# A change to a kernel

A Trainium2 kernel in raw Bass. Each change is traced through the code before it is run; then its result is given, and at the end why.

## The inputs

From the reference program:

~~~python
D_MODEL = 1024
BATCH = 1
SEQ = 128
DEPTH = 2
DEC_BATCH = 1
DEC_SEQ = 512
PAST_LEN = 128
GRID_W = 64
ROPE_THETA = 10000.0
EPS = 1e-6
Q_BLOCK = 128
N_BRANCH = 4
BRANCH_W = D_MODEL // 4
GDN_HEADS = 4
GDN_DK = BRANCH_W // GDN_HEADS
GDN_DV = BRANCH_W // GDN_HEADS
GDN_CHUNK = 64
CONV_K = 5
DIFF_HEADS = 4
DIFF_DV = BRANCH_W // DIFF_HEADS
DIFF_DQK = DIFF_DV // 2
SGU_GROUPS = 4
SGU_DIM = BRANCH_W // SGU_GROUPS
SPATIAL_CHUNK = 128
GQA_HEADS = 4
GQA_KV_HEADS = 2
GQA_DH = BRANCH_W // GQA_HEADS
N_GROUPS = 4
EXPERTS_PER_GROUP = 4
N_EXPERTS = N_GROUPS * EXPERTS_PER_GROUP
TOP_K_INNER = 2
D_EXPERT = D_MODEL // 4
IN_COLS = sum(IN_WIDTHS)
kernel_name = 'hybrid_diffusion_prefix_trunk'
~~~

The reference program's inputs, by name, type and shape:

~~~text
x_prompt: float32 [1, 128, 1024]
x_sample: float32 [1, 512, 1024]
state_gdn: float32 [1, 2, 2, 4, 64, 64]
cache_diff_k: float32 [1, 2, 128, 4, 64]
cache_diff_v: float32 [1, 2, 128, 4, 64]
cache_gqa_k: float32 [1, 2, 128, 2, 64]
cache_gqa_v: float32 [1, 2, 128, 2, 64]
c: float32 [1, 1024]
c_ctx: float32 [1024]
ada_w: float32 [2, 1024, 6144]
ada_b: float32 [2, 6144]
norm1: float32 [2, 1024]
norm2: float32 [2, 1024]
w_in: float32 [2, 1024, 6928]
gdn_conv: float32 [2, 5, 768]
gdn_a_log: float32 [2, 2, 4]
gdn_dt_bias: float32 [2, 2, 4]
gdn_norm: float32 [2, 64]
diff_lambda: float32 [2, 4, 32]
diff_norm: float32 [2, 64]
sgu_norm: float32 [2, 256]
sgu_ws: float32 [2, 4, 128, 128]
sgu_b: float32 [2, 4, 128]
gqa_qnorm: float32 [2, 64]
gqa_knorm: float32 [2, 64]
w_branch: float32 [2, 4, 256, 1024]
w_out: float32 [2, 1024, 1024]
moe_wg: float32 [2, 1024, 4]
moe_bg: float32 [2, 4]
moe_we: float32 [2, 1024, 16]
moe_be: float32 [2, 16]
moe_w1: float32 [2, 16, 1024, 256]
moe_w3: float32 [2, 16, 1024, 256]
moe_w2: float32 [2, 16, 256, 1024]
final_norm: float32 [1024]
~~~

## The kernel

This version passes the check below. Parts that the changes do not touch are left out, as marked.

~~~python
import math
from contextlib import ExitStack
import numpy as np
import concourse.bass as bass
from concourse import mybir
F32 = mybir.dt.float32
I32 = mybir.dt.int32
ALU = mybir.AluOpType
ACT = mybir.ActivationFunctionType
AX = mybir.AxisListType
P = 128
D = 1024
KD = D // P
# ... lines 14 to 16 left out
NT = T // P
EPS = 1e-6
GRID_W = 64
H = 4
DK = 64
NQKV = 6
CONV = 5
CONV_IN = CTX + LAT + 4 * (CONV // 2)
CONV_OUT = CONV_IN - 2 * (CONV // 2)
QKV_COLS = NQKV * P
TOK_COLS = 2064
GATE_COL = QKV_COLS + TOK_COLS
# ... lines 29 to 31 left out
LEVELS = [1, 2, 4, 8, 16, 32, 64]
MASKED = -1e30
BIG = 1e30
def constants():
# ... lines 36 to 38 left out
    parts, at, where = [], 0, {}
# ... lines 40 to 60 left out
    row, col = (tok // GRID_W).astype(np.float32), (tok % GRID_W).astype(np.float32)
# ... lines 62 to 69 left out
    put("first", np.tile(4.0 - np.arange(4), (P, 1)))
# ... lines 71 to 78 left out
MODB = XT + KD * T
# ... lines 80 to 83 left out
OALL = QPRE + NQKV * CONV_IN
RING = OALL + NT * D
RING_WORDS = 12288
TMP = RING + RING_WORDS
ARENA = TMP + 2048
class Own:
    def __init__(self, eng, sem):
        self.eng, self.sem, self.n = eng, sem, {}
    def tell(self, ins, sem):
        self.n[sem.name] = self.n.get(sem.name, 0) + 1
        ins.then_inc(sem, 1)
# ... lines 95 to 100 stand in the diff
    with ctx:
        def sb(name, shape, dt=F32):
            return ctx.enter_context(nc.sbuf_tensor(name, shape, dt))
        h = sb("h", [P, NT, D])
        consts = sb("consts", [P, sum(w for _, w in where.values())])
        cond = sb("cond", [P, KD, 2])
        arena = sb("arena", [P, ARENA])
        small = sb("small", [P, 780])
# ... lines 109 to 114 left out
        psum = ctx.enter_context(nc.psum_tensor("psum", [P, 8, 512], F32))
# ... lines 116 to 121 left out
        def c_(name):
            at, w = where[name]
# ... lines 124 to 140 left out
        def bank(i, n=1):
            return psum[:, i:i + n, :].rearrange("p a b -> p (a b)")
        ident, ones = c_("ident"), c_("ones")
        levels = c_("levels").rearrange("p (s d i) -> p s d i", s=len(LEVELS), d=2)
# ... lines 145 to 162 left out
        def bc(v, shape, axis):
            return v.unsqueeze(axis).broadcast_to([P, *shape])
# ... lines 165 to 168 left out
        s = sems("pro", "loaded x_loaded cond_loaded zeroed sig cond_ready table own")
        S0 = s
        with nc.Block() as block:
# ... lines 172 to 187 left out
            def _(v):
# ... lines 189 to 193 left out
                v.wait_ge(S0["sig"], 1)
                cin = ar(0, 2, KD).rearrange("p s k -> p k s")
                sg = ar(2 * KD, 2, KD).rearrange("p s k -> p k s")
                own.tell(nc.vector.tensor_tensor(cond[:, :, :], cin, sg, ALU.mult), S0["cond_ready"])
            @block.scalar
            def _(act):
                act.wait_ge(S0["cond_loaded"], 32)
                nc.scalar.activation(ar(2 * KD, 2 * KD), ar(0, 2 * KD), ACT.Sigmoid).then_inc(S0["sig"], 1)
# ... lines 202 to 208 stand in the diff
                        "mx e comb rl pt_ps pt_done o_ps o_done wt_ps wt_done vn z_ps z_done lam_e lam ssd sstd "
                        "vss")
        M = sems("merge", "lg0 lg1 lg2 h_in wo g1 wa0 wa1 own_a own_v own_p tr_ps tr_done sig up_ps prod sum mt_ps mt_done "
                          "out_ps gprod")
        R = sems("route", "modb own_a own_v std xm xt_ps xt_done w_in lg_ps e_in e_out e2_in e2_out assign "
                          "rank_ps slots stored")
        X = sems("exp", "ids_in w0 w1 w2 w3 w4 own_v st0 st1 xt_ps xt_done h_ps sig hdn y_ps y_v g2 fused")
        def modulate_tiles(eng_v, own, S, tmp, A_, B_, want=None):
# ... lines 217 to 223 left out
        GW = 256
# ... lines 225 to 227 left out
        gout = h[:, 4, :].rearrange("p (s n) -> p s n", s=4)
        gate_xt = ar(XT, KD, T)
        def load_gate_weights(sp, sem, chunk):
            at = GATE_COL + chunk * GW
            sp.dma_start(gw[chunk % 2], a["w_in"][ds(l, 1), :, at:at + GW].rearrange("a (k p) n -> p (a k) n", p=P))\
              .then_inc(sem, 16)
        def move_gates(sp, S, first, items):
            for i in items:
                c, t = i // NT, i % NT
                if t == NT - 1 and first + c + 2 < 2 * GCHUNKS:
                    sp.wait_ge(S["gl_ps"], i + 1)
                    load_gate_weights(sp, S[f"gw{c % 2}"], first + c + 2)
                sp.wait_ge(S["gl_done"], i + 1)
                sp.dma_start(gate_rows[t, :, (first + c) * GW:(first + c + 1) * GW], gout[:, i % 3, :])\
                  .then_inc(S[f"gs{i % 3}"], 16)
        def gate_moves_done(sp, S, first):
            for j in range(3):
                sp.wait_ge(S[f"gs{j}"], 16 * ((GITEMS - j + 2) // 3))
            for j in range(2):
                n = len([c for c in range(GCHUNKS) if c % 2 == j and first + c + 2 < 2 * GCHUNKS])
                sp.wait_ge(S[f"gw{j}"], 16 * n)
        def gate_filler(pe, S, bank_of):
            issued = [0]
            def fill(n):
                for _ in range(n):
                    i, k = issued[0] // KD, issued[0] % KD
                    c, t = i // NT, i % NT
                    if k == 0:
                        if t == 0 and c >= 2:
                            pe.wait_ge(S[f"gw{c % 2}"], 16 * (c // 2))
                        before = [j for j in range(i) if bank_of(j) == bank_of(i)]
                        if before:
                            pe.wait_ge(S["gl_done"], before[-1] + 1)
                    ins = nc.tensor.matmul(psum[:, bank_of(i), 0:GW], gate_xt[:, k, t * P:(t + 1) * P], gw[c % 2][:, k, :],
                                           start=(k == 0), stop=(k == KD - 1))
                    if k == KD - 1:
                        ins.then_inc(S["gl_ps"], 1)
                    issued[0] += 1
            return fill
        def gate_evacuator(act, own, S, bank_of):
            copied = [0]
            def evac(n):
                for i in range(copied[0], n):
# ... lines 271 to 277 stand in the diff
        l = layer_loop.__enter__()
        rows = ar(PTOK, 6 * D)
        ada_b = ar(PTOK + 6 * D, 6 * D)
# ... lines 281 to 283 left out
        with nc.Block() as block:
# ... lines 285 to 315 left out
            def _(v):
                own = Own(v, A["own"])
                v.wait_ge(A["rows_in"], 48)
                for n in range(12):
                    v.wait_ge(A["mod_ps"], n + 1)
                    dst = rows[0:2, n * 512:(n + 1) * 512]
                    add = nc.vector.tensor_tensor(dst, psum[0:2, n % 2, :], ada_b[0:2, n * 512:(n + 1) * 512], ALU.add)
# ... lines 323 to 337 left out
        def load_modb(sp, sem, scale, shift):
            for j, (st, at) in enumerate(((0, scale), (1, scale), (0, shift), (1, shift))):
                sp.dma_start(modb[:, j, :], mod_rows[st, at * D:(at + 1) * D].partition_broadcast(P)).then_inc(sem, 16)
        with nc.Block() as block:
# ... lines 342 to 374 left out
            def _(pe):
# ... lines 376 to 384 left out
                for i, (n, kind, x0, x1, x2) in enumerate(items):
                    first = i == 0 or items[i - 1][0] != n
# ... lines 387 to 426 left out
        qkv = ar(MODB, NQKV, CONV_OUT)
        o_all = ar(OALL, NT, D)
        g0 = RING
        kvtok = ar(g0, NT, 512)
        dtm = ar(g0 + 2560, 2, H, P)
        mm_ = ar(g0 + 3584, 2, H, P)
        bt = ar(g0 + 4608, 2, H, P)
        bs = ar(g0 + 5632, 2, H, P)
        X_ = ar(g0 + 6656, 2, H, P)
        Xt = ar(g0 + 7680, 2, H, P)
        T_ = ar(g0 + 8704, 2, H, P)
        r_ = ar(g0 + 9728, 2, 256)
        y_ = ar(g0 + 10240, 2, 256)
        kd_ = ar(g0 + 10752, 2, 256)
        S_ = ar(g0 + 11264, 4, P)
        sig = ar(TMP, 2, CONV_OUT)
# ... lines 443 to 448 left out
        la = sm(260, NT, 8)
        gcols = sm(300, NT, 16)
        gbk = sm(380, NT, 16)
# ... lines 452 to 456 left out
        def pos(t):
            return 0 if t == 0 else 2 * (CONV // 2) + t * P
        def tiles_of(step):
            return (0, 0) if step == 0 else (step, NT - step)
# ... lines 461 to 466 left out
        def blocks(x, s):
            return x.rearrange("p (h b c) -> p h b c", h=H, c=LEVELS[s])
        with nc.Block() as block:
            @block.sync
            def _(sp):
# ... lines 472 to 474 left out
                                 allow_slow_non_contiguous=True).then_inc(G["conv_in"], 16)
                for dst, src in ((dtb, a["gdn_dt_bias"][ds(l, 1)].rearrange("a d h -> (a d h)")),
                                 (alog, a["gdn_a_log"][ds(l, 1)].rearrange("a d h -> (a d h)")),
# ... lines 478 to 484 stand in the diff
                        sp.dma_start(outs["state"][0, ds(l, 1), d, hf::2].rearrange("a c k v -> k (a c) v"), blocks)\
                          .then_inc(G["s_out"], 16)
                sp.wait_ge(G["s_out"], 64)
                for hf in range(2):
                    for d in range(2):
                        blocks = S_[hf * DK:(hf + 1) * DK, 2 * d:2 * d + 2, hf * DK:(hf + 1) * DK]
                        sp.dma_start(blocks, a["state_gdn"][0, ds(l, 1), d, hf::2].rearrange("a c k v -> k (a c) v"))\
# ... lines 492 to 496 left out
            def _(pe):
                fill = gate_filler(pe, G, gdn_gate_bank)
# ... lines 499 to 511 left out
                for t in range(NT):
                    if t >= 2:
                        pe.wait_ge(G["tr_done"], t - 1)
                    for c in range(4):
                        ins = nc.tensor.transpose(psum[:, 4 + t % 2, c * P:(c + 1) * P],
                                                  qkv[:, 2 + c, pos(t):pos(t) + P], ident)
                    ins.then_inc(G["tr_ps"], 1)
                pe.wait_ge(G["la"], 1)
                for t in range(NT):
                    for d in range(2):
                        nc.tensor.matmul(psum[:, 0, t * 16 + 4 * d:t * 16 + 4 * d + 4], c_(f"tri{d}"),
                                         la[:, t, 4 * d:4 * d + 4], start=True, stop=True)
                    ins = nc.tensor.matmul(psum[:, 0, t * 16 + 8:t * 16 + 16], ones, la[:, t, :], start=True, stop=True)
                ins.then_inc(G["gcol_ps"], 1)
# ... lines 526 to 557 stand in the diff
                                rhs = ident if s == 0 else X_[:, d, hh, :]
# ... lines 559 to 566 stand in the diff
                            pe.wait_ge(G["t_done"], (step * (nl - 1) + s - 1) * 2 + d + 1)
                            for hh in range(H):
                                o = hh * DK
                                if s < nl - 1:
                                    nc.tensor.matmul(psum[:, 2 + d, o:o + DK], Xt[:, d, hh, :],
                                                     half(T_[:, d, hh, :], s, d), start=True, stop=True)
                                o += 256
# ... lines 574 to 580 stand in the diff
                    for d, t in enumerate(tiles):
                        pe.wait_ge(G["xt_new"], (step * nl + nl - 1) * 2 + d + 1)
                        for c in range(2):
                            nc.tensor.matmul(psum[:, d, c * P:(c + 1) * P], qkv[:, 2 + c, pos(t):pos(t) + P],
                                             S_[:, 2 * d + c, :], start=True, stop=True)
                            ins = nc.tensor.matmul(psum[:, d, 256 + c * P:256 + (c + 1) * P],
# ... lines 587 to 603 stand in the diff
                        ins.then_inc(G["st_ps"], 1)
                        for hh in range(H):
# ... lines 606 to 612 stand in the diff
                evac = gate_evacuator(act, own, G, gdn_gate_bank)
                for c in range(NQKV):
                    act.wait_ge(G["conv"], c + 1)
                    if c >= 2:
                        act.wait_ge(G["silu"], c - 1)
                    own.tell(nc.scalar.activation(sig[:, c % 2, :], qkv[:, c, :], ACT.Sigmoid), G["sig"])
                    evac(c + 1)
                own.link(nc.scalar.activation(alog, alog, ACT.Exp))
# ... lines 621 to 631 left out
                own.link(nc.scalar.activation(abe, abx, ACT.Exp))
                own.tell(nc.scalar.activation(abe, abe, ACT.Ln, bias=one_col), G["ab_exp"])
                for t in range(NT):
                    act.wait_ge(G["tr_ps"], t + 1)
                    own.tell(nc.scalar.activation(kvtok[:, t, :], psum[:, 4 + t % 2, :], ACT.Copy), G["tr_done"])
                act.wait_ge(G["gcols"], 1)
                own.link(nc.scalar.activation(eg, gcols[:, :, 0:8], ACT.Exp))
# ... lines 639 to 661 stand in the diff
                own.tell(nc.scalar.activation(otmp, ptok[:, :, C_GATE:C_GATE + 256], ACT.Sigmoid), G["osig"])
            @block.vector
            def _(v):
                own = Own(v, G["own_v"])
# ... lines 666 to 684 left out
                v.wait_ge(G["ab_exp"], 1)
                own.link(vec.scalar_tensor_tensor(la, ab[:, :, 0:8], 0.0, abe[:, :, 0:8], ALU.max, ALU.add))
                own.link(vec.tensor_tensor(la, la, bc(alog, [NT, 8], 1), ALU.mult))
                own.tell(vec.tensor_scalar(la, la, -1.0, None, ALU.mult), G["la"])
                own.link(vec.scalar_tensor_tensor(abx[:, :, 8:16], ab[:, :, 8:16], 0.0, abe[:, :, 8:16],
                                                  ALU.min, ALU.subtract))
                v.wait_ge(G["gcol_ps"], 1)
                own.link(vec.tensor_copy(gcols, psum[:, 0, 0:NT * 16].rearrange("p (t x) -> p t x", t=NT)))
                own.link(vec.tensor_tensor(gbk[:, :, 0:8], gcols[:, :, 0:8], abx[:, :, 8:16], ALU.subtract))
# ... lines 694 to 736 stand in the diff
                        own.link(vec.tensor_tensor(hd(oq[:, d, :]), hd(psum[:, d, 256:512]), egb, ALU.mult))
                    for d, t in enumerate(tiles):
                        v.wait_ge(G["st_ps"], 2 * step + d + 1)
                        if step == 1 and d == 0:
                            v.wait_ge(G["s_in"], 64)
                        for c in range(2):
                            for hf in range(2):
                                q = slice(hf * DK, (hf + 1) * DK)
                                hh = 8 + 4 * d + 2 * c + hf
# ... lines 746 to 755 stand in the diff
                        own.tell(vec.tensor_tensor(o_all[:, t, 0:256], o_all[:, t, 0:256], oq[:, d, :], ALU.add),
                                 G["o_done"])
                oA = lambda t: hd(o_all[:, t, 0:256])
                v.wait_ge(G["osum"], 1)
                own.tell(vec.tensor_reduce(oss, otmp.rearrange("p t (h d) -> p (t h) d", h=H), AX.X, ALU.add),
# ... lines 761 to 771 left out
            def _(g):
                own = Own(g, G["own_p"])
                for c in range(NQKV):
                    g.wait_ge(G["sig"], c + 1)
                    own.tell(nc.gpsimd.tensor_tensor(qkv[:, c, :], qkv[:, c, :], sig[:, c % 2, :], ALU.mult), G["silu"])
                nl = len(LEVELS)
                g.wait_ge(G["tr_done"], NT)
                g.wait_ge(G["gexps"], 1)
                for step in range(NT):
                    tiles = tiles_of(step)
# ... lines 782 to 800 stand in the diff
        QK_COLS = T + P
        qk = ar(g0, 7, QK_COLS)
        vcb, vcd = ar(g0 + 5376, 256), ar(g0 + 5632, 128)
        kcb, kcd = ar(g0 + 5760, 256), ar(g0 + 6016, 128)
        E2 = [ar(g0 + 6144, 2, 640), ar(TMP, 2, 640)]
        PT = [ar(g0 + 7424, 5, P), ar(TMP + 1280, 5, P)]
# ... lines 807 to 823 left out
        mx, lsm, rl = sm(712, 2), sm(766, 2, 2), sm(740, 2, 4)
# ... lines 825 to 835 left out
        with nc.Block() as block:
            @block.sync
            def _(sp):
                clear(sp, "gdn")
                for dst, src in ((qg, a["gqa_qnorm"]), (kg, a["gqa_knorm"]), (dng, a["diff_norm"]), (sgn, a["sgu_norm"])):
                    sp.dma_start(dst, src[ds(l, 1)].rearrange("a d -> (a d)").partition_broadcast(P)).then_inc(B["in_b"], 16)
# ... lines 842 to 847 left out
                for dst, src in ((kcb, a["cache_diff_k"]), (vcb, a["cache_diff_v"]), (kcd, a["cache_gqa_k"]),
                                 (vcd, a["cache_gqa_v"])):
                    sp.dma_start(dst, src[0, ds(l, 1)].rearrange("a s h d -> (a s) (h d)")).then_inc(B["in_ws"], 16)
                for dst, src in ((outs["dk"], ptok[:, 0, C_KB:C_KB + 256]), (outs["dv"], ptok[:, 0, C_VB:C_VB + 256]),
                                 (outs["gv"], ptok[:, 0, C_VD:C_VD + 128])):
                    sp.dma_start(dst[0, ds(l, 1)].rearrange("a s h d -> (a s) (h d)"), src).then_inc(B["ctx_out"], 16)
# ... lines 854 to 861 left out
            def _(pe):
                tr = nc.tensor.transpose
                fill = gate_filler(pe, B, att_gate_bank)
# ... lines 865 to 899 left out
                def scores(i):
                    for n in units_of[i]:
                        t, j, u = units[n]
                        qcol = 0 if t == 0 else P + P * t
                        kcol, nk = (0, P) if t == 0 else (P, 5 * P)
                        if j < H:
                            hh = 2 * j + u
                            chunk, kchunk, base, w = hh // 4, 4 + hh // 4, 32 * (hh % 4), 32
                        else:
                            g = j - H
                            chunk, kchunk, base, w = 2 + g % 2, 6, DK * (g // 2), DK
# ... lines 911 to 930 left out
                def values(i):
# ... lines 932 to 934 left out
                    if i:
                        pe.wait_ge(B["o_done"], i)
                    else:
                        pe.wait_ge(B["gl_done"], ATT_PRE)
# ... lines 939 to 960 left out
            def _(act):
                own = Own(act, B["own_a"])
                evac = gate_evacuator(act, own, B, att_gate_bank)
# ... lines 964 to 975 left out
                for i in range(6):
# ... lines 977 to 983 left out
                    own.tell(nc.scalar.activation(qk[:, 4:7, cols], psum[:, 1, 0:384]
                                                  .rearrange("p (a b) -> p a b", a=3), ACT.Copy), B["tr_done"])
                    if i >= 2:
                        evac(3 + i)
                def exps(i):
                    for u, n in enumerate(units_of[i]):
                        nk = P if units[n][0] == 0 else 5 * P
                        act.wait_ge(B["mx"], n + 1)
# ... lines 992 to 998 stand in the diff
                for i, (t, j) in enumerate(att_items):
                    nk = P if t == 0 else 5 * P
                    if i + 1 < len(att_items):
                        exps(i + 1)
# ... lines 1003 to 1009 stand in the diff
                act.wait_ge(B["ssd"], 1)
                own.tell(nc.scalar.activation(dss, dss, ACT.Sqrt, bias=eps_col, scale=1.0 / DK), B["sstd"])
            @block.vector
            def _(v):
# ... lines 1014 to 1043 left out
                for g in range(H):
                    v.wait_ge(B["z_ps"], g + 1)
                    own.tell(vec.scalar_tensor_tensor(
                        o_all[:, :, 512 + g * DK:512 + (g + 1) * DK],
                        psum[:, 2 + g % 2, 0:NT * DK].rearrange("p (t d) -> p t d", t=NT), bT[:, g:g + 1],
                        ptok[:, :, C_U + g * DK:C_U + (g + 1) * DK], ALU.add, ALU.mult), B["z_done"])
                def maxima(i):
                    for n in units_of[i]:
                        nk = P if units[n][0] == 0 else 5 * P
# ... lines 1053 to 1070 stand in the diff
                def outputs(i):
# ... lines 1072 to 1078 stand in the diff
                    if i + 1 < len(att_items):
                        maxima(i + 1)
                    if i < len(att_items):
# ... lines 1082 to 1087 stand in the diff
                own.link(vec.reciprocal(dss, dss))
                for t in range(NT):
                    x = o_all[:, t, 256:512].rearrange("p (h d) -> p h d", h=H)
                    own.link(vec.tensor_tensor(x, x, bc(dss[:, t * H:(t + 1) * H], [H, DK], 2), ALU.mult))
                    own.link(vec.tensor_tensor(x, x, bc(dng, [H, DK], 1), ALU.mult))
# ... lines 1093 to 1123 left out
        lgt = [ar(RING + 2048 + i * NT * 512, NT, 512) for i in range(3)]
        sg = ar(RING + 2048 + 3 * NT * 512, 2, 512)
        wout = ar(QPRE, KD, D)
        pr = ar(TMP, 2, 512)
        wM, lM = [M["wa0"], M["wa1"]], [M["lg0"], M["lg1"], M["lg2"]]
        gparts = [(n, c, t) for c in range(2) for n in range(H) for t in range(NT)]
        with nc.Block() as block:
            @block.sync
            def _(sp):
                clear(sp, "att")
                for i in range(2 * H):
                    c, n = i // H, i % H
                    if i >= 2:
                        sp.wait_ge(M["up_ps"], NT * (i - 1))
                    sp.dma_start(wbr[i % 2], a["w_branch"][ds(l, 1), n, :, c * 512:(c + 1) * 512]
                                 .rearrange("a (k p) n -> p (a k) n", p=P)).then_inc(wM[i % 2], 16)
                    if i >= 3:
                        sp.wait_ge(M["sig"], NT * (i - 2))
                    at = n * D + c * 512
                    sp.dma_start(lgt[i % 3], gate_rows[:, :, at:at + 512].rearrange("t p n -> p t n"))\
                      .then_inc(lM[i % 3], 16)
                    if i == 2:
                        for st in range(2):
                            sp.dma_start(modb[:, st, :], mod_rows[st, 2 * D:3 * D].partition_broadcast(P))\
                              .then_inc(M["g1"], 16)
                        sp.dma_start(h[:, :, :], h_rows).then_inc(M["h_in"], 16)
                        sp.wait_ge(M["tr_done"], NT)
                        sp.dma_start(wout, a["w_out"][ds(l, 1)].rearrange("a (k p) n -> p (a k) n", p=P))\
                          .then_inc(M["wo"], 16)
            @block.tensor
            def _(pe):
# ... lines 1155 to 1165 left out
                pe.wait_ge(M["tr_done"], NT)
                for i, (n, c, t) in enumerate(gparts):
# ... lines 1168 to 1170 left out
                    if i >= 4:
                        pe.wait_ge(M["prod"], i - 3)
# ... lines 1173 to 1175 left out
                    ins.then_inc(M["up_ps"], 1)
                turn(merged, M["mt_done"], M["mt_ps"], lambda t: pe.wait_ge(M["sum"], len(gparts) - NT + t + 1))
                pe.wait_ge(M["mt_done"], NT)
                for i in range(2 * NT):
                    c, t = i // NT, i % NT
                    pe.wait_ge(M["wo"], 16)
                    if i >= 2:
                        pe.wait_ge(M["gprod"], i - 1)
# ... lines 1184 to 1186 left out
                    ins.then_inc(M["out_ps"], 1)
            @block.scalar
            def _(act):
                own = Own(act, M["own_a"])
                for dst, S_ps, S_done in ((oT, M["tr_ps"], M["tr_done"]), (None, None, None), (xt, M["mt_ps"], M["mt_done"])):
                    if dst is None:
                        for i in range(len(gparts)):
                            j = i // NT
# ... lines 1195 to 1201 stand in the diff
                        own.tell(nc.scalar.activation(dst[:, :, t * P:(t + 1) * P],
                                                      bank(2 * (t % 2), 2).rearrange("p (k t) -> p k t", k=KD),
                                                      ACT.Copy), S_done)
            @block.vector
            def _(v):
                own = Own(v, M["own_v"])
                for i, (n, c, t) in enumerate(gparts):
                    v.wait_ge(M["sig"], i + 1)
# ... lines 1210 to 1216 stand in the diff
                v.wait_ge(M["sum"], len(gparts))
                for i in range(2 * NT):
                    c, t = i // NT, i % NT
                    v.wait_ge(M["out_ps"], i + 1)
                    own.tell(nc.vector.tensor_tensor(pr[:, i % 2, :], psum[:, 4 + i % 2, :],
                                                     modb[:, 0 if t == 0 else 1, c * 512:(c + 1) * 512], ALU.mult),
                             M["gprod"])
                    own.link(nc.vector.tensor_tensor(h[:, t, c * 512:(c + 1) * 512], h[:, t, c * 512:(c + 1) * 512],
                                                     pr[:, i % 2, :], ALU.add))
            @block.gpsimd
            def _(g):
                own = Own(g, M["own_p"])
                for i, (n, c, t) in enumerate(gparts):
# ... lines 1230 to 1238 stand in the diff
        lg = sm(20, NT, 20)
        bge = sm(120, 20)
        m4, oh_g = sm(140, NT, 4), sm(160, NT, 4)
# ... lines 1242 to 1252 left out
        with nc.Block() as block:
# ... lines 1254 to 1287 left out
                    nc.tensor.matmul(o, c_("before"), assign[:, t, :], start=(t == 0), stop=True)
# ... lines 1289 to 1308 left out
            def _(v):
# ... lines 1310 to 1323 left out
                first = bc(c_("first"), [NT, 4], 1)
# ... lines 1325 to 1406 left out
        with nc.Block() as block:
# ... lines 1408 to 1487 left out
            def _(act):
# ... lines 1489 to 1491 left out
                def evac(i, u):
                    j = i * U + u
                    act.wait_ge(X["xt_ps"], j + 1 + C)
                    act.wait_ge(X["h_ps"], free(j, u) + C)
                    nc.scalar.activation(xgT[:, u % 2, :], bank(0, 2), ACT.Copy).then_inc(X["xt_done"], 1)
                with act.Fori(0, MT // U) as i:
                    evac(i, 0)
                    for u in range(U):
# ... lines 1500 to 1502 left out
                        nc.scalar.activation(sgx[:, u % 2, :], psum[:, 2 + u % 2, 0:256], ACT.Silu).then_inc(X["sig"], 1)
# ... lines 1504 to 1508 left out
            def _(v):
# ... lines 1510 to 1512 left out
                with v.Fori(0, MT // U) as i:
                    for u in range(U):
                        j = i * U + u
                        v.wait_ge(X["sig"], j + 1)
# ... lines 1517 to 1521 left out
                        vec.tensor_copy(yv[:, u % 2, :], bank(4 + 2 * (u % 2), 2)).then_inc(X["y_v"], 1)
# ... lines 1523 to 1536 left out
        with nc.Block() as block:
            @block.sync
            def _(sp):
                sp.dma_start(fgain, a["final_norm"].partition_broadcast(P)).then_inc(F["gain"], 16)
                for t in range(NT):
                    sp.wait_ge(F["done"], t + 1)
                    dst = outs["y_prompt"][0] if t == 0 else outs["y_sample"][0, (t - 1) * P:t * P, :]
                    sp.dma_start(dst, fout[:, t, :]).then_inc(F["out"], 16)
# ... lines 1545 to 1567 left out
def kernel(**inputs):
# ... lines 1569 to 1574 left out
    given.update(consts=table, layer_consts=layer, ids=ids)
# ... lines 1576 to 1578 left out
    outs = {name: nc.dram_tensor(f"out_{name}", shape, F32, kind="ExternalOutput").ap() for name, shape in _OUTS}
# ... lines 1580 to 1582 left out
~~~

## The check

Each version is built for the chip and then run in the instruction-level simulator with its race detector on. The run must end, and the outputs must be finite and agree with the reference within bounds. A version can fail by a data race, a semaphore race, a deadlock, NaN or inf, wrong values, a read of memory that it has not written, or a refusal by the build. The simulator fills memory that was never written with NaN and refuses most reads of bytes that still belong to an earlier tile. The race detector takes semaphore waits and drains, with what follows from them, as order. Queue order serves between TensorE's matmuls and transposes, except in the row-tile case below; on another engine it does not order a compute instruction's write after an earlier compute instruction's read, whatever the distance. It also counts as data races, when nothing orders them, two engines on one PSUM bank and 32-partition quadrant, reads included; two matmuls from different row tiles of one tiling mode into one bank and quadrant; and two Pool instructions in which different Q7 cores both read or both write the same 16 partitions, the cores being counted from each operand's start partition. A wait on an engine's compute instruction covers its earlier compute instructions. Most reads of SBUF or PSUM bytes last written under another tensor's name are refused, padding included.

## Change 1, to the kernel above

~~~diff
--- before.py
+++ after.py
@@ -95,6 +95,11 @@
         self.eng.wait_ge(sem, self.n[sem.name])
     def link(self, ins):
         self.tell(ins, self.sem)
+    def send(self, ins, sem):
+        self.n[sem.name] = self.n.get(sem.name, 0) + 1
+        ins.then_inc(sem, 1)
+    def settle(self, sem):
+        self.eng.wait_ge(sem, self.n[sem.name])
 def build(nc, a, outs, where):
     ctx = ExitStack()
     ds = bass.ds
@@ -202,7 +207,7 @@
         A = sems("ada", "w0 w1 w2 rows_in mod_ps row_done stored own")
         N1 = sems("norm1", "h_out gate_w modb w0 w1 w2 own_a own_v std xm xt_ps xt_done proj_ps evac_a evac_v")
         G = sems("gdn", "gl_ps gl_done gw0 gw1 gs0 gs1 gs2 conv_in tiny_in own_a own_v own_p conv sig silu sq ssq sqrt qkn tr_ps tr_done ab_abs "
-                        "ab_exp la gcol_ps gcols gexps kkg_ps gsub dt dtm bs t_ps t_done u_ps x_new xt_new "
+                        "ab_exp la gcol_ps gcols gexps g_ps kk_ps kq_ps gsub dt bt mm bs t_ps t_done u_ps x_new xt_new "
                         "ksqs_ps r_new y_ps y_done my_ps o_done kd st_ps s_new s_in s_out zero osum oreduced "
                         "ostd osig ofin")
         B = sems("att", "gl_ps gl_done gw0 gw1 gs0 gs1 gs2 in_b in_ws own_a own_v own_p sq rstd_in rstd qd_ready roped tr_ps tr_done ctx_out sc_ps "
@@ -271,7 +276,7 @@
                     act.wait_ge(S["gl_ps"], i + 1)
                     if i >= 3:
                         act.wait_ge(S[f"gs{i % 3}"], 16 * (i // 3))
-                    own.tell(nc.scalar.activation(gout[:, i % 3, :], psum[:, bank_of(i), 0:GW], ACT.Copy), S["gl_done"])
+                    own.send(nc.scalar.activation(gout[:, i % 3, :], psum[:, bank_of(i), 0:GW], ACT.Copy), S["gl_done"])
                 copied[0] = max(copied[0], n)
             return evac
         layer_loop = nc.Fori(0, DEPTH)
@@ -478,7 +483,7 @@
                                  (gng, a["gdn_norm"][ds(l, 1)].rearrange("a d -> (a d)"))):
                     sp.dma_start(dst, src.partition_broadcast(P)).then_inc(G["tiny_in"], 16)
                 move_gates(sp, G, 0, range(14))
-                sp.wait_ge(G["s_new"], 2)
+                sp.wait_ge(G["s_new"], 8)
                 for hf in range(2):
                     for d in range(2):
                         blocks = S_[hf * DK:(hf + 1) * DK, 2 * d:2 * d + 2, hf * DK:(hf + 1) * DK]
@@ -526,32 +531,36 @@
                 pe.wait_ge(G["tr_done"], NT)
                 pe.wait_ge(G["gcols"], 1)
                 nl = len(LEVELS)
-                for step in range(NT):
-                    tiles = tiles_of(step)
-                    for d, t in enumerate(tiles):
-                        if step:
-                            pe.wait_ge(G["xt_new"], 2 * nl * step)
-                            pe.wait_ge(G["s_new"], 2 * step)
-                            pe.wait_ge(G["o_done"], 2 * step)
+                def decay_rows(step):
+                    for d, t in enumerate(tiles_of(step)):
                         for hh in range(H):
-                            base, c = (hh % 2) * DK, hh // 2
-                            kt = qkv[base:base + DK, 2 + c, pos(t):pos(t) + P]
-                            qt = qkv[base:base + DK, c, pos(t):pos(t) + P]
                             o = slice(hh * P, (hh + 1) * P)
-                            o2 = slice((2 * d + c) * P, (2 * d + c + 1) * P)
-                            nc.tensor.matmul(psum[:, hh % 2, o2], kt, kt, start=True, stop=True)
-                            nc.tensor.matmul(psum[:, 2 + hh % 2, o2], kt, qt, start=True, stop=True)
                             nc.tensor.matmul(psum[:, 4 + d, o], la[:, t, 4 * d + hh:4 * d + hh + 1].broadcast_to([P, P]),
                                              c_(f"tri{d}"), start=True, stop=False)
                             ins = nc.tensor.matmul(psum[:, 4 + d, o], ident, c_(f"neg{d}"), start=False, stop=True)
-                        ins.then_inc(G["kkg_ps"], 1)
-                    fill(3)
+                        ins.then_inc(G["g_ps"], 1)
+                decay_rows(0)
+                for step in range(NT):
+                    tiles = tiles_of(step)
+                    for S_free, first, col in (("s_new", 0, 2), ("o_done", 2, 0)):
+                        if step:
+                            pe.wait_ge(G[S_free], (8 if first == 0 else 2) * step)
+                            pe.wait_ge(G["xt_new"], 2 * nl * step)
+                        for d, t in enumerate(tiles):
+                            for hh in range(H):
+                                base, c = (hh % 2) * DK, hh // 2
+                                kt = qkv[base:base + DK, 2 + c, pos(t):pos(t) + P]
+                                other = qkv[base:base + DK, col + c, pos(t):pos(t) + P]
+                                ins = nc.tensor.matmul(psum[:, first + hh % 2, (2 * d + c) * P:(2 * d + c + 1) * P],
+                                                       kt, other, start=True, stop=True)
+                        ins.then_inc(G["kk_ps"] if first == 0 else G["kq_ps"], 1)
+                    fill(6)
                     for s in range(nl):
                         for d in range(2):
                             n = (step * nl + s) * 2 + d
                             pe.wait_ge(G["bs"], n + 1)
                             if s == 0:
-                                pe.wait_ge(G["dtm"], 2 * step + 2)
+                                pe.wait_ge(G["bt"], 2 * step + 2)
                             if s:
                                 pe.wait_ge(G["x_new"], (step * (nl - 1) + s - 1) * 2 + d + 1)
                             for hh in range(H):
@@ -559,8 +568,11 @@
                                 ins = nc.tensor.matmul(psum[:, d, hh * P:(hh + 1) * P], bs[:, d, hh, :], rhs,
                                                        start=True, stop=True)
                             ins.then_inc(G["t_ps"], 1)
-                        fill(3)
+                        if s == 2 and step < NT - 1:
+                            decay_rows(step + 1)
+                        fill(2)
                         if s == 0:
+                            pe.wait_ge(G["mm"], 2 * step + 2)
                             continue
                         for d in range(2):
                             pe.wait_ge(G["xt_new"], (step * nl + s - 1) * 2 + d + 1)
@@ -574,7 +586,7 @@
                                 ins = nc.tensor.matmul(psum[:, 2 + d, o:o + DK], T_[:, d, hh, :],
                                                        half(Xt[:, d, hh, :], s, 1 - d), start=True, stop=True)
                             ins.then_inc(G["u_ps"], 1)
-                        fill(3)
+                        fill(2)
                     pe.wait_ge(G["zero"], 1)
                     if step == 1:
                         pe.wait_ge(G["s_in"], 64)
@@ -587,17 +599,19 @@
                                                    qkv[:, c, pos(t):pos(t) + P], S_[:, 2 * d + c, :],
                                                    start=True, stop=True)
                         ins.then_inc(G["ksqs_ps"], 1)
-                    fill(2)
+                    fill(6)
                     for d, t in enumerate(tiles):
                         pe.wait_ge(G["r_new"], 2 * step + d + 1)
                         for hh in range(H):
                             ins = nc.tensor.matmul(psum[:, 2 + d, hh * DK:(hh + 1) * DK], Xt[:, d, hh, :],
                                                    r_[:, d, hh * DK:(hh + 1) * DK], start=True, stop=True)
                         ins.then_inc(G["y_ps"], 1)
-                    fill(2)
+                    fill(6)
                     for d, t in enumerate(tiles):
                         pe.wait_ge(G["y_done"], 2 * step + d + 1)
                         pe.wait_ge(G["kd"], 2 * step + d + 1)
+                        if step < NT - 1:
+                            pe.wait_ge(G["gsub"], 2 * step + d + 3)
                         for c in range(2):
                             ins = nc.tensor.matmul(psum[:, 4 + d, c * P:(c + 1) * P], kd_[:, d, c * P:(c + 1) * P],
                                                    y_[:, d, c * P:(c + 1) * P], start=True, stop=True)
@@ -606,7 +620,7 @@
                             ins = nc.tensor.matmul(psum[:, 2 + d, 256 + hh * DK:256 + (hh + 1) * DK], mm_[:, d, hh, :],
                                                    y_[:, d, hh * DK:(hh + 1) * DK], start=True, stop=True)
                         ins.then_inc(G["my_ps"], 1)
-                    fill(2)
+                    fill(4)
             @block.scalar
             def _(act):
                 own = Own(act, G["own_a"])
@@ -639,23 +653,26 @@
                 own.link(nc.scalar.activation(ekd[:, :, 0:8], gbk[:, :, 8:16], ACT.Exp))
                 own.tell(nc.scalar.activation(ekd[:, :, 8:16], gcols[:, :, 8:16], ACT.Exp), G["gexps"])
                 nl = len(LEVELS)
-                for step in range(NT):
+                def decays(step):
                     for d in range(2):
                         act.wait_ge(G["gsub"], 2 * step + d + 1)
-                        own.tell(nc.scalar.activation(dtm[:, d], dtm[:, d], ACT.Exp), G["dt"])
-                    evac(10 + 6 * step)
+                        own.send(nc.scalar.activation(dtm[:, d], dtm[:, d], ACT.Exp), G["dt"])
+                decays(0)
+                for step in range(NT):
                     for s in range(1, nl):
                         for d in range(2):
                             act.wait_ge(G["t_ps"], (step * nl + s) * 2 + d + 1)
                             if s >= 2:
                                 act.wait_ge(G["u_ps"], (step * (nl - 1) + s - 2) * 2 + d + 1)
-                            own.tell(nc.scalar.activation(T_[:, d].rearrange("p a b -> p (a b)"), psum[:, d, :],
+                            own.send(nc.scalar.activation(T_[:, d].rearrange("p a b -> p (a b)"), psum[:, d, :],
                                                           ACT.Copy), G["t_done"])
-                        evac(10 + (48 * step + 6 * s) // KD)
+                        evac(10 + (48 * step + 4 * s + 4) // KD)
+                        if s == 4 and step < NT - 1:
+                            decays(step + 1)
                     for d in range(2):
                         act.wait_ge(G["y_ps"], 2 * step + d + 1)
-                        own.tell(nc.scalar.activation(y_[:, d, :], psum[:, 2 + d, 0:256], ACT.Copy), G["y_done"])
-                    evac(10 + (48 * step + 44) // KD)
+                        own.send(nc.scalar.activation(y_[:, d, :], psum[:, 2 + d, 0:256], ACT.Copy), G["y_done"])
+                    evac(10 + 6 * (step + 1))
                 evac(GITEMS)
                 act.wait_ge(G["oreduced"], 1)
                 own.tell(nc.scalar.activation(oss, oss, ACT.Sqrt, bias=eps_col, scale=1.0 / DK), G["ostd"])
@@ -694,43 +711,49 @@
                 own.tell(vec.tensor_tensor(gbk[:, :, 8:16], gcols[:, :, 8:16], gbk[:, :, 0:8], ALU.subtract), G["gcols"])
                 v.wait_ge(G["gexps"], 1)
                 nl = len(LEVELS)
+                def decay_exponents(step):
+                    for d, t in enumerate(tiles_of(step)):
+                        v.wait_ge(G["g_ps"], 2 * step + d + 1)
+                        own.send(vec.tensor_tensor(dtm[:, d], psum[:, 4 + d, :].rearrange("p (a b) -> p a b", a=H),
+                                                   bc(gbk[:, t, 4 * d:4 * d + 4], [H, P], 2), ALU.subtract), G["gsub"])
+                decay_exponents(0)
                 for step in range(NT):
                     tiles = tiles_of(step)
-                    for d, t in enumerate(tiles):
-                        v.wait_ge(G["kkg_ps"], 2 * step + d + 1)
-                        own.tell(vec.tensor_tensor(dtm[:, d], psum[:, 4 + d, :].rearrange("p (a b) -> p a b", a=H),
-                                                   bc(gbk[:, t, 4 * d:4 * d + 4], [H, P], 2), ALU.subtract), G["gsub"])
+                    heads = lambda x: x.rearrange("p (c r) i -> p r c i", r=2)
+                    prod = lambda b, d: psum[:, b:b + 2, 2 * d * P:2 * (d + 1) * P].rearrange("p r (c i) -> p r c i", c=2)
+                    v.wait_ge(G["dt"], 2 * step + 2)
+                    v.wait_ge(G["kk_ps"], step + 1)
                     for d in range(2):
-                        v.wait_ge(G["dt"], 2 * step + d + 1)
-                        v.wait_ge(G["kkg_ps"], 2 * step + 2)
-                        heads = lambda x: x.rearrange("p (c r) i -> p r c i", r=2)
-                        prod = lambda b: psum[:, b:b + 2, 2 * d * P:2 * (d + 1) * P]\
-                            .rearrange("p r (c i) -> p r c i", c=2)
-                        own.link(vec.tensor_tensor(heads(mm_[:, d]), prod(2), heads(dtm[:, d]), ALU.mult))
-                        own.tell(vec.tensor_tensor(heads(bt[:, d]), prod(0), heads(dtm[:, d]), ALU.mult), G["dtm"])
+                        own.send(vec.tensor_tensor(heads(bt[:, d]), prod(0, d), heads(dtm[:, d]), ALU.mult), G["bt"])
+                    v.wait_ge(G["kq_ps"], step + 1)
+                    for d in range(2):
+                        own.send(vec.tensor_tensor(heads(mm_[:, d]), prod(2, d), heads(dtm[:, d]), ALU.mult), G["mm"])
                     idb = bc(ident, [H, P], 1)
                     for s in range(nl):
+                        if s == 3 and step < NT - 1:
+                            own.settle(G["mm"])
+                            decay_exponents(step + 1)
                         for d in range(2):
                             if s == 0:
                                 v.wait_ge(G["t_ps"], (step * nl) * 2 + d + 1)
-                                own.tell(vec.tensor_tensor(X_[:, d], idb, psum[:, d, :].rearrange(
+                                own.send(vec.tensor_tensor(X_[:, d], idb, psum[:, d, :].rearrange(
                                     "p (a b) -> p a b", a=H), ALU.subtract), G["x_new"])
-                                own.tell(vec.tensor_tensor(Xt[:, d], idb, bs[:, d], ALU.subtract), G["xt_new"])
+                                own.send(vec.tensor_tensor(Xt[:, d], idb, bs[:, d], ALU.subtract), G["xt_new"])
                                 continue
                             v.wait_ge(G["u_ps"], (step * (nl - 1) + s - 1) * 2 + d + 1)
                             if s < nl - 1:
                                 x = halves(X_[:, d], s, d)
-                                own.tell(vec.tensor_tensor(x, x, blocks(psum[:, 2 + d, 0:256], s), ALU.subtract),
+                                own.send(vec.tensor_tensor(x, x, blocks(psum[:, 2 + d, 0:256], s), ALU.subtract),
                                          G["x_new"])
                             x = halves(Xt[:, d], s, 1 - d)
-                            own.tell(vec.tensor_tensor(x, x, blocks(psum[:, 2 + d, 256:512], s), ALU.subtract),
+                            own.send(vec.tensor_tensor(x, x, blocks(psum[:, 2 + d, 256:512], s), ALU.subtract),
                                      G["xt_new"])
                     hd = lambda x: x.rearrange("p (a b) -> p a b", a=H)
                     for d, t in enumerate(tiles):
                         v.wait_ge(G["ksqs_ps"], 2 * step + d + 1)
                         egb = bc(eg[:, t, 4 * d:4 * d + 4], [H, DK], 2)
                         own.link(vec.tensor_tensor(hd(r_[:, d, :]), hd(psum[:, d, 0:256]), egb, ALU.mult))
-                        own.tell(vec.tensor_tensor(r_[:, d, :], kvtok[:, t, 256:512], r_[:, d, :], ALU.subtract),
+                        own.send(vec.tensor_tensor(r_[:, d, :], kvtok[:, t, 256:512], r_[:, d, :], ALU.subtract),
                                  G["r_new"])
                     for d, t in enumerate(tiles):
                         egb = bc(eg[:, t, 4 * d:4 * d + 4], [H, DK], 2)
@@ -746,10 +769,7 @@
                                 ins = vec.scalar_tensor_tensor(
                                     S_[q, 2 * d + c, q], S_[q, 2 * d + c, q], ekd[q, t, hh:hh + 1],
                                     psum[q, 4 + d, c * P + hf * DK:c * P + (hf + 1) * DK], ALU.mult, ALU.add)
-                                if c and hf:
-                                    own.tell(ins, G["s_new"])
-                                else:
-                                    own.link(ins)
+                                own.send(ins, G["s_new"])
                     for d, t in enumerate(tiles):
                         v.wait_ge(G["my_ps"], 2 * step + d + 1)
                         own.link(vec.tensor_tensor(oq[:, d, :], oq[:, d, :], psum[:, 2 + d, 256:512], ALU.add))
@@ -782,19 +802,19 @@
                     for d, t in enumerate(tiles):
                         if step:
                             g.wait_ge(G["st_ps"], 2 * (step - 1) + d + 1)
-                        own.tell(nc.gpsimd.tensor_tensor(
+                        own.send(nc.gpsimd.tensor_tensor(
                             kd_[:, d, :].rearrange("p (a b) -> p a b", a=H),
                             kvtok[:, t, 0:256].rearrange("p (a b) -> p a b", a=H),
                             bc(ekd[:, t, 4 * d:4 * d + 4], [H, DK], 2), ALU.mult), G["kd"])
                     for s in range(nl):
                         for d in range(2):
                             if s == 0:
-                                g.wait_ge(G["dtm"], 2 * step + d + 1)
+                                g.wait_ge(G["bt"], 2 * step + d + 1)
                             else:
                                 g.wait_ge(G["t_ps"], (step * nl + s - 1) * 2 + d + 1)
                                 if s == 1:
                                     g.wait_ge(G["xt_new"], (step * nl) * 2 + d + 1)
-                            own.tell(nc.gpsimd.tensor_tensor(bs[:, d], bt[:, d], bc(levels[:, s, d, :], [H, P], 1),
+                            own.send(nc.gpsimd.tensor_tensor(bs[:, d], bt[:, d], bc(levels[:, s, d, :], [H, P], 1),
                                                              ALU.mult), G["bs"])
                 g.wait_ge(G["o_done"], 2 * NT)
                 own.tell(nc.gpsimd.tensor_tensor(otmp, o_all[:, :, 0:256], o_all[:, :, 0:256], ALU.mult), G["osum"])
@@ -992,7 +1012,7 @@
                         if i >= 2:
                             act.wait_ge(B["pt_ps"], i - 1)
                             act.wait_ge(B["rl"], i - 1)
-                        own.tell(nc.scalar.activation(E2[i % 2][:, u, 0:nk], bank(2 * (n % 2), 2)[:, 0:nk], ACT.Exp,
+                        own.send(nc.scalar.activation(E2[i % 2][:, u, 0:nk], bank(2 * (n % 2), 2)[:, 0:nk], ACT.Exp,
                                                       bias=mx[:, n % 2:n % 2 + 1], accum_out=lsm[:, i % 2, u:u + 1]),
                                  B["e"])
                 exps(0)
@@ -1003,7 +1023,7 @@
                     act.wait_ge(B["pt_ps"], i + 1)
                     if i >= 2:
                         act.wait_ge(B["o_ps"], i - 1)
-                    own.tell(nc.scalar.activation(PT[i % 2][:, 0:nk // P, :].rearrange("p a b -> p (a b)"),
+                    own.send(nc.scalar.activation(PT[i % 2][:, 0:nk // P, :].rearrange("p a b -> p (a b)"),
                                                   bank(4, 2)[:, 0:nk], ACT.Copy), B["pt_done"])
                     if i >= 8:
                         evac(ATT_PRE + i - 7)
@@ -1053,18 +1073,20 @@
                         v.wait_ge(B["sc_ps"], n + 1)
                         if n >= 2:
                             v.wait_ge(B["e"], n - 1)
-                        own.tell(vec.tensor_reduce(mx[:, n % 2:n % 2 + 1], bank(2 * (n % 2), 2)[:, 0:nk], AX.X,
+                        own.send(vec.tensor_reduce(mx[:, n % 2:n % 2 + 1], bank(2 * (n % 2), 2)[:, 0:nk], AX.X,
                                                    ALU.max, negate=True), B["mx"])
                 def combine(i):
                     t, j = att_items[i]
                     nk = P if t == 0 else 5 * P
                     v.wait_ge(B["e"], units_of[i][-1] + 1)
+                    if i >= 2:
+                        v.wait_ge(B["o_done"], i - 1)
                     r, sums, E_ = rl[:, i % 2, :], lsm[:, i % 2, :], E2[i % 2]
                     if j < H:
                         own.link(vec.reciprocal(r[:, 0:2], sums))
                         own.tell(vec.scalar_tensor_tensor(r[:, 2:3], sums[:, 0:1], r[:, 1:2], neglam,
                                                           ALU.mult, ALU.mult), B["rl"])
-                        own.tell(vec.scalar_tensor_tensor(E_[:, 0, 0:nk], E_[:, 1, 0:nk], r[:, 2:3], E_[:, 0, 0:nk],
+                        own.send(vec.scalar_tensor_tensor(E_[:, 0, 0:nk], E_[:, 1, 0:nk], r[:, 2:3], E_[:, 0, 0:nk],
                                                           ALU.mult, ALU.add), B["comb"])
                     else:
                         own.tell(vec.reciprocal(r[:, 0:1], sums[:, 0:1]), B["rl"])
@@ -1072,7 +1094,7 @@
                     t, j = att_items[i]
                     v.wait_ge(B["o_ps"], i + 1)
                     at = (256 + j * DK) if j < H else (768 + (j - H) * DK)
-                    own.tell(vec.tensor_scalar(o_all[:, t, at:at + DK], psum[:, 6, 0:DK], rl[:, i % 2, 0:1],
+                    own.send(vec.tensor_scalar(o_all[:, t, at:at + DK], psum[:, 6, 0:DK], rl[:, i % 2, 0:1],
                                                None, ALU.mult), B["o_done"])
                 maxima(0)
                 for i in range(len(att_items) + 1):
@@ -1082,6 +1104,7 @@
                         combine(i)
                     if i:
                         outputs(i - 1)
+                own.settle(B["o_done"])
                 own.link(vec.tensor_tensor(vn, o_all[:, :, 256:512], o_all[:, :, 256:512], ALU.mult))
                 own.tell(vec.tensor_reduce(dss, vn.rearrange("p t (h d) -> p (t h) d", h=H), AX.X, ALU.add), B["ssd"])
                 v.wait_ge(B["sstd"], 1)
@@ -1195,7 +1218,7 @@
                             act.wait_ge(lM[j % 3], 16 * (j // 3 + 1))
                             if i >= 2:
                                 act.wait_ge(M["prod"], i - 1)
-                            own.tell(nc.scalar.activation(sg[:, i % 2, :], lgt[j % 3][:, i % NT, :], ACT.Sigmoid), M["sig"])
+                            own.send(nc.scalar.activation(sg[:, i % 2, :], lgt[j % 3][:, i % NT, :], ACT.Sigmoid), M["sig"])
                         continue
                     for t in range(NT):
                         act.wait_ge(S_ps, t + 1)
@@ -1210,7 +1233,7 @@
                     v.wait_ge(M["up_ps"], i + 1)
                     if i >= 2:
                         v.wait_ge(M["sum"], i - 1)
-                    own.tell(nc.vector.tensor_tensor(pr[:, i % 2, :], sg[:, i % 2, :], psum[:, 4 + i % 4, :], ALU.mult),
+                    own.send(nc.vector.tensor_tensor(pr[:, i % 2, :], sg[:, i % 2, :], psum[:, 4 + i % 4, :], ALU.mult),
                              M["prod"])
                 v.wait_ge(M["g1"], 32)
                 v.wait_ge(M["h_in"], 16)
@@ -1230,9 +1253,10 @@
                     g.wait_ge(M["prod"], i + 1)
                     dst = merged[:, t, c * 512:(c + 1) * 512]
                     if n == 0:
-                        own.tell(nc.gpsimd.tensor_copy(dst, pr[:, i % 2, :]), M["sum"])
+                        own.send(nc.gpsimd.tensor_copy(dst, pr[:, i % 2, :]), M["sum"])
                     else:
-                        own.tell(nc.gpsimd.tensor_tensor(dst, dst, pr[:, i % 2, :], ALU.add), M["sum"])
+                        g.wait_ge(M["sum"], i - NT + 1)
+                        own.send(nc.gpsimd.tensor_tensor(dst, dst, pr[:, i % 2, :], ALU.add), M["sum"])
         xm5 = ar(PTOK, NT, D)
         wge = ar(RING, KD, 20)
         junk2 = ar(OALL, D)
~~~

### Trace

1. Inventory, in diff order.
- `Own` gains `send` (count, increment, no wait) and `settle` (wait on the own count).
- `G` loses kkg_ps and dtm, and gains g_ps, kk_ps, kq_ps, bt, mm.
- Gate evacuation uses `send`; buffer gout.
- Sync's s_new threshold goes 2 -> 8.
- PE: `decay_rows` (banks 4, 5) runs one step ahead; kk (banks 0, 1) and kq (banks 2, 3) are split; fills are redistributed; a gsub wait precedes st.
- Scalar: `decays` runs ahead; T_ and y_ are sent; evac counts change.
- Vector: `decay_exponents` runs ahead at s==3 behind `settle(mm)`; X_, Xt, bt, mm_, r_, S_ are sent.
- Pool: kd_ and bs are sent.
- Attention: E2, PT, mx, comb and outputs are sent; `combine` gets an o_done wait; a settle follows the loop.
- Merge: sg, pr and merged are sent; Pool gets a sum wait.

2. Semaphore count. The printed names give pro 8, ada 8, norm1 15, gdn 57, att 39, merge 21, route 17, exp 18 and a handful for the final stage, about 190 names. It fits, since the phases share pools.

3. gout. Item i writes slot i%3 after gs[i%3] >= 16*(i//3). That DMA of item i-3 had itself waited for gl_done i-2. So both the DMA's read and the older write are ordered. Closed.

4. s_new. Each step sends 2*2*2 = 8 increments. Sync waits 8 and PE waits 8*step; Vector's step 1 updates wait s_in 64, so 8 is exactly step 0. S_ in place at step k: Vector waits st_ps, and PE had waited s_new 8k before kk. For k=1 s_in also covers it. Ordered.

5. Banks 4, 5. Is decay_rows(step+1), at s==2, ordered after Vector's earlier reads? The gsub(step) reads precede bt(step), and PE waited bt 2*step+2. The state reads of step-1 are covered by s_new 8*step. Before st of the step, PE waits gsub 2*step+d+3: step 0, d=0 gives 3, which is the first gsub of step 1. At step 4 no wait is needed, since gsub 9 and 10 were awaited in step 3. Closed.

6. Banks 0, 1. kk at step k overwrites ksqs. Its readers (r_, then oq) precede s_new on Vector, so s_new 8k covers both. Scalar's T_ read at s=6 was awaited through t_done. Then t(s=0) overwrites kk after bt 2*step+2, so both d reads are done. The 64-row matmuls with base 0 go to bank 0 and those with base 64 to bank 1, so no bank mixes the two row tiles. The crossings to 128-row matmuls have the s_new and bt waits between them.

7. Banks 2, 3. kq waits o_done 2*step, after the my reads, with y_done and xt_new before it. u(s=1) comes after `pe.wait_ge(G["mm"], 2 * step + 2)`, which stands before the `continue`. Ordered.

8. dtm. Vector's bt and mm read dtm, then decay_exponents(step+1) overwrites it on the same engine. Would queue order be all there is? `own.settle(G["mm"])` waits for the last mm, which covers the bt instructions too. Scalar's exp(step) was awaited by dt 2*step+2; exp(step+1) waits for gsub. bt at step+1 waits kk_ps, behind PE's bs waits, so Pool's last bt read is finished.

9. X_ and Xt without self waits. At s, Vector rewrites X_ and Xt in place. It waits u_ps(s,d); PE before u(s,d) waited xt_new (step*nl+s-1)*2+d+1, which is Xt(s-1,d), issued after X_(s-1,d). For s=1, step 0, d=0 this is 1, the s=0 write. At s=0 of a later step, t_ps lies behind all older PE reads and their waits. Read-after-write and write-after-read both close through PE.

10. T_, y_, bs, kd_. T_(s) waits u_ps(s-1); at s=1 t_ps of the new step lies behind the old u in PE order. PE had waited t_done before that u. y_ waits y_ps, behind old st and my. bs(s) waits t_ps(s-1), for which PE waited bs(s-1); at s=1 also xt_new, for Vector's bs read. bs at s=0 follows the st_ps wait. kd_ waits st_ps(step-1). All Pool operands shown cover the partitions from 0, so the cores keep their own lanes.

11. Is there a cycle? Fills per step: 6+2+6*4+6+6+4 = 48, as before (3+3+36+6). Scalar's evac after s asks 4s+4 matmuls; PE has issued 4s+6 after t(s) without needing t_done(s). Before y_ps, PE fills 38, starting item 14 of step 0, which with two alternating gate banks needs gl_done 13; evac at s=6 gives 10+28//8 = 13. The bank function is left out, but the old code had item 15 against evac 14 there, so one bank alone would already have stopped it. evac(16) asks fill 48, reached after y_done. Sync parks after moving 14 items; item 15 needs only DMA 12. No cycle there.

12. Cycle around the look-ahead. Vector at s==3 needs g_ps, issued at PE s==2 after x_new(s=1); Scalar at s==4 needs gsub, and T_(4) is already sent. PE's gsub wait before st is met by Vector work at s==3. No loop.

13. Attention. mx[n%2] is rewritten after e n-1, covering Scalar's read and the old write. E2 waits pt_ps i-1 and rl i-1. rl[i%2] is rewritten in combine(i) while outputs(i-2) reads it: the new o_done i-1 wait covers that, and outputs(i-2) was issued one iteration earlier, so it cannot block. PT waits o_ps i-1. vn reads o_all after `own.settle(B["o_done"])`. PE's comb wait is among the left-out lines, untouched.

14. Merge. sg waits prod i-1, pr waits sum i-1. merged at (c,n,t) accumulates on item i-NT; `g.wait_ge(M["sum"], i - NT + 1)` covers exactly it: i=5 waits 1. The last sum is awaited by Vector and PE. Final sends elsewhere are followed by told instructions on the same engine.

15. Riskiest new access: the early rewrite of dtm and banks 4, 5. It closes by settle(mm) and the gsub wait before st. Every dropped self wait has a path through another engine or an added wait. The forecast is a pass; the remaining doubt sits in left-out lines.

Verdict before the run: it passes the check (chance of passing: 84 in 100).

### Result

The version passed the check.

## Why change 1 passed

A near version failed with a data race:

~~~text
RaceCondition: Single-core race (core 0)
WRITE(small) without proper synchronization with prior op READ(small) which is DVE instruction #419, but this WRITE is only synchronized with DVE instructions through #418.
Prior Instruction I-6191 : DVE TensorScalarPtr wait:S[b27]>=1 out=[dt.float32@arena_set+23680:[[42880, 128], [1, 64]]] in=[dt.float32@psum_set+3072:[[4096, 128], [1, 64]], dt.float32@small_set+740:[[780, 128], [1, 1]]] op0=AluOpType.mult reverse0=False op1=AluOpType.bypass reverse1=False apply_transpose=False is_tensor_scalar_addr=False is_scalar_tensor_tensor=False is_tensor_tensor_scan=False negate_second_output=False  update:S[b28]++1
[cut]
~~~

From that version to this one:

~~~diff
--- before.py
+++ after.py
@@ -1080,4 +1080,6 @@
                     nk = P if t == 0 else 5 * P
                     v.wait_ge(B["e"], units_of[i][-1] + 1)
+                    if i >= 2:
+                        v.wait_ge(B["o_done"], i - 1)
                     r, sums, E_ = rl[:, i % 2, :], lsm[:, i % 2, :], E2[i % 2]
                     if j < H:
~~~

In `combine(i)` the reciprocal rewrites slot `rl[:, i % 2, :]`, which `outputs(i - 2)` reads as its scalar. The old `own.tell` made Vector wait for each output; `own.send` drops that wait. The check's rule decides: on an engine other than TensorE, queue order does not put a write after an earlier read, whatever the distance.

The near version lacks `if i >= 2: v.wait_ge(B["o_done"], i - 1)`. Its message names the reader: DVE #419, reading `small_set+740`, the base of `rl`, and `psum_set+3072`, which is bank 6 (6 * 512), with a wait for `S[b27]>=1`. That is `outputs(0)`, which waits for `o_ps` 1. The write was ordered only through #418. The writer's text is cut; likely it is the reciprocal of `combine(2)`, the next write to slot 0.

With the line, `combine(2)` waits for `o_done` 1, the increment of `outputs(0)` itself. For general i, i - 1 increments cover outputs 0 to i - 2. `outputs(i - 2)` is issued in loop trip i - 1, so the wait cannot block itself. The other rewrites have waits too: `own.settle(G["mm"])` for `dtm`, the `gsub` wait before the state matmuls for banks 4 and 5, and `g.wait_ge(M["sum"], i - NT + 1)` for `merged`.

On a chip. No chip run of this version is shown, and a pass in the simulator leaves that open.

The trace in hindsight. The forecast was right. Step 13 decided the case the near run exposes: it names `outputs(i-2)` as the reader of `rl[i%2]` and the `o_done` i-1 wait as the cover. Recounted: 8 `s_new` increments a step, 48 fills before and after, 38 fills before `y_ps`, evac 13 at s=6, and gsub threshold 3 at step 0, d=0 all hold. Step 15 ranked `dtm` and banks 4 and 5 as riskiest; no run shows those lines removed (not run). Step 11 inferred the alternating gate banks from the old code's counts, since the bank function is left out, and step 13 left PE's `comb` wait unseen. The pass settles both doubts for the simulator only.

To carry over. When a self wait after a Vector instruction is dropped, check its reads as well as its writes: for each double-buffered slot, find the wait that covers the last same-engine read before the rewrite two items later.
